# A change to a kernel

A Trainium2 kernel in Tile. Each change is traced through the code before it is run; then its result is given, and at the end why.

## The inputs

From the reference program:

~~~python
D_MODEL = 1024
BATCH = 1
SEQ = 1024
DEPTH = 1
SWA_Q_HEADS = 8
SWA_KV_HEADS = 2
SWA_GROUP = SWA_Q_HEADS // SWA_KV_HEADS
FOX_HEADS = 8
HEAD_DIM = D_MODEL // (SWA_Q_HEADS + FOX_HEADS)
D_SWA = SWA_Q_HEADS * HEAD_DIM
D_SWA_KV = SWA_KV_HEADS * HEAD_DIM
D_FOX = FOX_HEADS * HEAD_DIM
D_MIX = D_SWA + D_FOX
WINDOW = 128
BLOCK = 128
D_FF = 2816
MACARON = 0.5
ALPHA = (2.0 * DEPTH) ** 0.25
BETA = (8.0 * DEPTH) ** -0.25
LN_EPS = 1e-5
RMS_EPS = 1e-6
N_MODS = 9
IN_SPLITS = (D_SWA, D_SWA_KV, D_SWA_KV, D_FOX, D_FOX, D_FOX, FOX_HEADS)
D_IN = D_SWA + 2 * D_SWA_KV + 3 * D_FOX + FOX_HEADS
kernel_name = "hymba_swa_sink_fox_macaron_deepnorm_adaln"
_drawn_inputs = setup_inputs
def setup_inputs(seed: int = 0) -> dict:
    key = jax.random.key(seed)
    ks = jax.random.split(key, 32)
    f32 = jnp.float32
    L, D = DEPTH, D_MODEL
    nrm = lambda k, shape: jax.random.normal(k, shape, f32)
    x = nrm(ks[0], (BATCH, SEQ, D))
    c = nrm(ks[1], (BATCH, D))
    w_ada = nrm(ks[2], (L, D, N_MODS * D)) * (0.5 * D ** -0.5)
    b_ada = nrm(ks[3], (L, N_MODS * D)) * 0.01
    ffn1_w_gate = nrm(ks[4], (L, D, D_FF)) * D ** -0.5
    ffn1_w_up = nrm(ks[5], (L, D, D_FF)) * D ** -0.5
    ffn1_w_down = nrm(ks[6], (L, D_FF, D)) * (BETA * D_FF ** -0.5)
    w_q_a = nrm(ks[7], (L, D, D_SWA)) * D ** -0.5
    w_k_a = nrm(ks[8], (L, D, D_SWA_KV)) * D ** -0.5
    w_v_a = nrm(ks[9], (L, D, D_SWA_KV)) * (BETA * D ** -0.5)
    w_q_b = nrm(ks[10], (L, D, D_FOX)) * D ** -0.5
    w_k_b = nrm(ks[11], (L, D, D_FOX)) * D ** -0.5
    w_v_b = nrm(ks[12], (L, D, D_FOX)) * (BETA * D ** -0.5)
    w_f = nrm(ks[13], (L, D, FOX_HEADS)) * D ** -0.5
    w_in = jnp.concatenate([w_q_a, w_k_a, w_v_a, w_q_b, w_k_b, w_v_b, w_f], axis=-1)
    b_forget = 2.0 + 0.5 * nrm(ks[14], (L, FOX_HEADS))
    swa_sinks = 0.5 * nrm(ks[15], (L, SWA_Q_HEADS))
    grp_gain = 1.0 + 0.02 * nrm(ks[16], (L, D_MIX))
    w_out = nrm(ks[17], (L, D_MIX, D)) * (BETA * D_MIX ** -0.5)
    ffn2_w_gate = nrm(ks[18], (L, D, D_FF)) * D ** -0.5
    ffn2_w_up = nrm(ks[19], (L, D, D_FF)) * D ** -0.5
    ffn2_w_down = nrm(ks[20], (L, D_FF, D)) * (BETA * D_FF ** -0.5)
    ln1_g = 1.0 + 0.02 * nrm(ks[21], (L, D))
    ln1_b = 0.02 * nrm(ks[22], (L, D))
    ln2_g = 1.0 + 0.02 * nrm(ks[23], (L, D))
    ln2_b = 0.02 * nrm(ks[24], (L, D))
    ln3_g = 1.0 + 0.02 * nrm(ks[25], (L, D))
    ln3_b = 0.02 * nrm(ks[26], (L, D))
    return {"x": x, "c": c, "w_ada": w_ada, "b_ada": b_ada,
            "ffn1_w_gate": ffn1_w_gate, "ffn1_w_up": ffn1_w_up, "ffn1_w_down": ffn1_w_down,
            "w_in": w_in, "b_forget": b_forget, "swa_sinks": swa_sinks,
            "grp_gain": grp_gain, "w_out": w_out,
            "ffn2_w_gate": ffn2_w_gate, "ffn2_w_up": ffn2_w_up, "ffn2_w_down": ffn2_w_down,
            "ln1_g": ln1_g, "ln1_b": ln1_b, "ln2_g": ln2_g, "ln2_b": ln2_b,
            "ln3_g": ln3_g, "ln3_b": ln3_b}
def setup_inputs(seed=0):
    import zlib
    import numpy as np
    out = dict(_drawn_inputs(seed))
    spreads = {}
    factors = {'b_ada': 4.163,
     'swa_sinks': 6.107,
     'grp_gain': 16.62,
     'ln2_g': 2.862,
     'ln2_b': 2.816,
     'ln3_g': 7.774,
     'ln3_b': 7.832}
    for name, (base, spread) in spreads.items():
        noise = np.random.default_rng([zlib.crc32(name.encode()), seed]).standard_normal(out[name].shape)
        drawn = base * np.exp(spread * noise) if base else spread * noise
        out[name] = __import__('jax').numpy.asarray(drawn.astype(out[name].dtype))
    for name, factor in factors.items():
        out[name] = (out[name] * factor).astype(out[name].dtype)
    return out
~~~

## The kernel

This version passes the check below.

~~~python
import math
import concourse.bass as bass
import concourse.tile as tile
from concourse import mybir
from concourse._compat import with_exitstack
F32 = mybir.dt.float32
F32R = mybir.dt.float32r
AF = mybir.ActivationFunctionType
ALU = mybir.AluOpType
PSUM = bass.MemoryType.PSUM
DRAM = bass.MemoryType.DRAM
P = 128
D = 1024
S = 1024
HT = 512
KD = D // P
NT = S // P
DFF = 2816
NF = DFF // P
NG = NF // 2
HD = 64
NH = 8
ALPHA = 2.0 ** 0.25
LN_EPS = 1e-5
RMS_EPS = 1e-6
BIG = 1e30
QS = 1.0 / math.sqrt(HD)
NV1 = 5 * HD
NV2 = 5 * HD + NH
TAIL = 4
RING = dict(h=(14, 8192), z=(4, 4096), q=(4, 4096), w=(6, 4096), u=(6, 2048), t=(7, 2048), b=(2, 4096))
BANK = dict(mm=3, o=1, y=2, tp=2)
@with_exitstack
def layer_kernel(ctx, tc, xT, x, c, adaT, adab, wg1, wu1, wd1, wqk, wv1, wv2, bf, sinks,
                 gain, wout, wg2, wu2, wd2, lnrow, lncol, consts, albias, out):
    nc = tc.nc
    V, A, G, T, DMA = nc.vector, nc.scalar, nc.gpsimd, nc.tensor, nc.sync
    sb = ctx.enter_context(tc.tile_pool(name="sb", bufs=1))
    ps = ctx.enter_context(tc.tile_pool(name="ps", bufs=1, space=PSUM))
    dr = ctx.enter_context(tc.tile_pool(name="dr", bufs=1, space=DRAM))
    uid = [0]
    def mk(pool, shape, dt, tag, bufs):
        uid[0] += 1
        return pool.tile(shape, dt, tag=tag, name=f"{tag}_{uid[0]}", bufs=bufs)
    def st(tag, shape, dt=F32):
        assert 4 * math.prod(shape[1:]) <= RING[tag][1], (tag, shape)
        return mk(sb, shape, dt, tag, RING[tag][0])
    def const(shape, name, dt=F32):
        return sb.tile(shape, dt, tag=name, name=name, bufs=1)
    def small(shape, tag, bufs=2):
        return mk(sb, shape, F32, "s_" + tag, bufs)
    def psum(tag):
        return mk(ps, [P, HT], F32, tag, BANK[tag])
    def dram(shape, name, dt=F32):
        return dr.tile(shape, dt, tag=name, name=name, bufs=1)
    ident = const([P, P], "ident")
    upper = const([P, P], "upper")
    cmask = const([P, P], "cmask")
    ones = const([P, P], "ones")
    nhalf = const([P, 8], "nhalf")
    bcol = const([P, 72], "bcol")
    modc = const([P, 72], "modc")
    lnc = const([P, 6, KD], "lnc")
    gaincol = const([P, KD], "gaincol")
    bfb = const([P, NH], "bfb")
    sinkb = const([P, NH], "sinkb")
    nsink = const([P, NH], "nsink")
    def mod(m):
        return modc[:, m * KD:(m + 1) * KD]
    def mod_b(m):
        return bcol[:, m * KD:(m + 1) * KD]
    def split(hi, lo, src):
        A.copy(hi, src)
        V.tensor_tensor(lo, src, hi.bitcast(F32), ALU.subtract)
    def mm3(o, lh, ll, rh, rl, start, stop):
        T.matmul(o, lh, rh, start=start, stop=False)
        T.matmul(o, lh, rl, start=False, stop=False)
        T.matmul(o, ll, rh, start=False, stop=stop)
    def halves(t):
        return [t[:, :HT], t[:, HT:]]
    def htiles():
        return [st("h", [P, 4, HT], F32R) for _ in range(2)]
    silu = st("b", [P, D])
    def ada_mul(w, j):
        m = j // KD
        s = 0.125 if m in (2, 8) else 0.5
        V.tensor_tensor_reduce(w, w, silu, scale=s, scalar=bcol[:, j:j + 1], op0=ALU.mult,
                               op1=ALU.add, accum_out=modc[:, j:j + 1])
    def ada_block(m, d):
        j = m * KD + d
        w = st("q", [P, D])
        DMA.dma_start(w, adaT[j * P:(j + 1) * P, :])
        ada_mul(w, j)
    gate_row = dram([3, KD, P], "gate_row")
    def gate_store(i, m):
        pt = psum("tp")
        T.transpose(pt[:KD, :P], mod(m), ident)
        r = small([32, P], "row", 1)[:KD]
        A.copy(r, pt[:KD, :P])
        DMA.dma_start(gate_row[i], r)
    def gate_load(i):
        g = st("b", [P, D])
        DMA.dma_start(g, gate_row[i].rearrange("a b -> (a b)").partition_broadcast(P))
        return g
    def rows2(i, scale=None):
        rr = st("h", [P, 2, D])
        for q in range(2):
            DMA.dma_start(rr[:, q], lnrow[i + q].partition_broadcast(P))
            if scale is not None:
                G.tensor_scalar(rr[:, q], rr[:, q], scale, None, op0=ALU.mult)
        return [rr[:, 0], rr[:, 1]]
    def ln_stats(src):
        s6 = small([P, 2, 6], "bn", 4)
        V.bn_stats(s6[:, 0], src[:, :HT])
        V.bn_stats(s6[:, 1], src[:, HT:])
        mv = small([P, 2], "mv", 4)
        V.bn_aggr(mv, s6)
        ve = small([P, 1], "ve", 4)
        V.tensor_scalar(ve, mv[:, 1:2], LN_EPS, None, op0=ALU.add)
        rs = small([P, 1], "rs", 4)
        G.tensor_tensor(rs, ve, nhalf[:, :1], ALU.pow)
        return mv, rs
    def ln_norm(src):
        mv, rs = ln_stats(src)
        V.tensor_scalar(src, src, mv[:, 0:1], rs, op0=ALU.subtract, op1=ALU.mult)
    def fold_mod(i, msh, msc, name):
        scc = const([P, KD], name + "_sc")
        shc = const([P, KD], name + "_sh")
        V.tensor_tensor(scc, lnc[:, 2 * i], mod(msc), ALU.mult)
        V.tensor_tensor(shc, lnc[:, 2 * i + 1], mod(msc), ALU.mult)
        V.tensor_tensor(shc, shc, mod(msh), ALU.add)
        return scc, shc
    def ht_chunk(zn, m, d, dst):
        pt = psum("tp")
        for k in range(4):
            T.transpose(pt[:, k * P:(k + 1) * P], zn[k][:, d * P:(d + 1) * P], ident)
        A.activation(dst, pt, AF.Identity, bias=m[1][:, d:d + 1], scale=m[0][:, d:d + 1])
    ANAMES = ("A11", "S1", "A12", "A22", "S2", "S3", "S4")
    aT = [dram([7, NG, P, HT], f"aT{i}") for i in range(2)]
    def a_store(ai, g, a):
        def store(n, src):
            i = ANAMES.index(n)
            DMA.dma_start(aT[ai][i:i + 2, g].rearrange("q p c -> p q c"), src.rearrange("p (q c) -> p q c", q=2))
        (a11, a21), (a12, a22) = halves(a[0]), halves(a[1])
        s = st("q", [P, S])
        s4 = st("q", [P, HT])
        s2, s3 = halves(s)
        G.tensor_tensor(s3, a11, a21, ALU.subtract)
        G.tensor_tensor(a21, a21, a22, ALU.add)
        store("A11", a[0])
        G.tensor_tensor(s2, a21, a11, ALU.subtract)
        store("S2", s)
        store("A12", a[1])
        G.tensor_tensor(s4, a12, s2, ALU.subtract)
        DMA.dma_start(aT[ai][6, g], s4)
    def t_sum(n, hd, ops, d, eng):
        b11, b12 = halves(hd[d])
        b21, b22 = halves(hd[d + 4])
        if n == "T1":
            t = ops["t1", d] = st("t", [P, HT])
            eng.tensor_tensor(t, b12, b11, ALU.subtract)
        elif n == "T3":
            t = b12
            eng.tensor_tensor(t, b22, b12, ALU.subtract)
        elif n == "T2":
            t = b22
            eng.tensor_tensor(t, b22, ops["t1", d], ALU.subtract)
        else:
            t = b21
            eng.tensor_tensor(t, b21, b22, ALU.subtract)
        ops["s" + n, d] = t
    def t_split(n, ops, d):
        if n not in ops:
            ops[n] = htiles()
        split(ops[n][0][:, d], ops[n][1][:, d], ops["s" + n, d])
    ORDER = (1, 6, 2, 7, 5, 3, 4)
    ORDER0 = (1, 2, 5, 3, 6, 7, 4)
    def w_ops(w, c, order=ORDER):
        r = {}
        for i in range(2):
            for k in range(2):
                t = st("u", [P, 4 * P])
                DMA.dma_start(t, w[c + i, :, 4 * k:4 * k + 4, :].rearrange("p a b -> p (a b)"))
                r[i, k] = t
        res = {}
        def put(name, src):
            o = st("w", [P, 2, 4 * P], F32R)
            split(o[:, 0], o[:, 1], src)
            res[name] = o
        s1, s2 = st("t", [P, 4 * P]), st("t", [P, 4 * P])
        src = {1: r[0, 0], 2: r[0, 1], 3: r[0, 1], 4: r[1, 1], 5: s1, 6: s2, 7: r[1, 0]}
        for i in order:
            if i in (5, 6) and 0 not in res:
                res[0] = True
                G.tensor_tensor(s1, r[1, 0], r[1, 1], ALU.add)
                G.tensor_tensor(s2, s1, r[0, 0], ALU.subtract)
            if i == 7:
                G.tensor_tensor(r[1, 0], r[0, 0], r[1, 0], ALU.subtract)
            if i == 3:
                G.tensor_tensor(r[0, 1], r[0, 1], s2, ALU.subtract)
            put(i, src[i])
        return res
    BOP = {1: "B11", 2: "B21", 3: "B22", 4: "T4", 5: "T1", 6: "T2", 7: "T3"}
    BANKS = "y mm y o mm y mm".split()
    def product(i, wo, ops, bank):
        p = psum(bank)
        w, (bh, bl) = wo[i], ops[BOP[i]]
        for d in range(4):
            ds = slice(d * P, (d + 1) * P)
            mm3(p, w[:, 0, ds], w[:, 1, ds], bh[:, d], bl[:, d], d == 0, d == 3)
        return p
    def seven(wo, ops, use, order=ORDER):
        p = {}
        def pr(*need):
            for i in order[len(p):]:
                if all(j in p for j in need):
                    break
                p[i] = product(i, wo, ops, BANKS[len(p)])
            return p[need[0]]
        p1 = st("t", [P, HT])
        A.copy(p1, pr(1))
        if order[1] == 2:
            c11 = st("t", [P, HT])
            V.tensor_tensor(c11, pr(2), p1, ALU.add)
            use(0, 0, c11)
        u2 = st("t", [P, HT])
        V.tensor_tensor(u2, pr(6), p1, ALU.add)
        if order[1] != 2:
            V.tensor_tensor(p1, pr(2), p1, ALU.add)
            use(0, 0, p1)
        u3 = st("t", [P, HT])
        V.tensor_tensor(u3, pr(7), u2, ALU.add)
        V.tensor_tensor(u2, pr(5), u2, ALU.add)
        c22 = st("t", [P, HT])
        V.tensor_tensor(c22, pr(5), u3, ALU.add)
        use(1, 1, c22)
        V.tensor_tensor(u2, pr(3), u2, ALU.add)
        use(0, 1, u2)
        V.tensor_tensor(u3, pr(4), u3, ALU.add)
        use(1, 0, u3)
    def gu_group(g, wg, wu, ops, wo_g, ai, after_g, order):
        a = [st("z", [P, S]) for _ in range(2)]
        def use_gate(j, hf, t):
            s = halves(a[j])[hf]
            A.activation(s, t, AF.Tanh, scale=0.5)
            V.scalar_tensor_tensor(s, s, 1.0, t, op0=ALU.add, op1=ALU.mult)
        def use_up(j, hf, t):
            s = halves(a[j])[hf]
            V.tensor_tensor(s, s, t, ALU.mult)
        wo_u = w_ops(wu, 2 * g, order)
        seven(wo_g, ops, use_gate, order)
        nxt = after_g()
        seven(wo_u, ops, use_up, order)
        a_store(ai, g, a)
        return nxt
    def gate_up(wg, wu, ops, ai, g0, wo, order, hook=None):
        for g in range(g0, NG):
            wo = gu_group(g, wg, wu, ops, wo, ai, (lambda: w_ops(wg, 2 * g + 2)) if g + 1 < NG else (lambda: None),
                          order if g == g0 else ORDER)
            if hook:
                hook(g)
    DOWN = (("A11", "B11"), ("A12", "B21"), ("S4", "B22"), ("S2", "T2"), ("S1", "T1"), ("S3", "T3"), ("A22", "T4"))
    PBANKS = ("y y mm mm", "mm o y y", "mm mm mm o")
    def down(ai, wd, gate, alpha, load, steps_a, tail=TAIL):
        cols = [slice(0, HT), slice(HT, D)]
        raw = {}
        mixed = {}
        sums = {}
        def home(kind, g):
            if g < 8:
                if g % 4 == 0:
                    raw[kind, g // 4] = st("h", [P, 4, HT])
                t = raw[kind, g // 4][:, g % 4]
            else:
                if g not in mixed:
                    mixed[g] = st("h", [P, 4, HT])
                t = mixed[g][:, ("B11", "B21", "B22", "B12").index(kind)]
            i, j = int(kind[1]) - 1, int(kind[2]) - 1
            DMA.dma_start(t, wd[(2 * g + i) * P:(2 * g + i + 1) * P, cols[j]])
            raw[kind, 0, g] = t
            return t
        def weight(kind, g):
            if kind in ("B11", "B21", "B22"):
                return home(kind, g)
            if kind == "T2":
                b12 = home("B12", g)
                b11, b21, b22 = (raw[k, 0, g] for k in ("B11", "B21", "B22"))
                G.tensor_tensor(b11, b12, b11, ALU.subtract)
                t = st("t", [P, HT])
                V.tensor_tensor(t, b22, b11, ALU.subtract)
                G.tensor_tensor(b21, t, b21, ALU.subtract)
                return t
            if kind == "T1":
                b12 = raw["B12", 0, g]
                G.tensor_tensor(b12, raw["B22", 0, g], b12, ALU.subtract)
            return raw[{"T1": "B11", "T3": "B12", "T4": "B21"}[kind], 0, g]
        def operands(an, bn, g, ring):
            if ring == "h":
                t = st("h", [P, 2, 2, HT], F32R)
                a, w = t[:, 0], t[:, 1]
            else:
                a, w = (st(q, [P, 2, HT], F32R) for q in (ring[0], ring[-1]))
            r = st("u", [P, HT])
            DMA.dma_start(r, aT[ai][ANAMES.index(an), g])
            split(a[:, 0], a[:, 1], r)
            split(w[:, 0], w[:, 1], weight(bn, g))
            return a, w
        def stash():
            return st("h", [P, 4, HT])
        def add_to(xt, k, n, s):
            y = xt[k][:, cols[n]]
            G.tensor_tensor(s, s, gate[:, cols[n]], ALU.mult)
            V.scalar_tensor_tensor(y, y, alpha, s, op0=ALU.mult, op1=ALU.add)
        def late_c12(k):
            V.tensor_tensor(x3[:, k], x3[:, k], u4[:, k], ALU.add)
            add_to(xs[0], k, 1, x3[:, k])
        todo = []
        xs = []
        for i, (an, bn) in enumerate(DOWN):
            banks = [psum(q) for q in PBANKS[i % 3].split()]
            def mul(a, w, g, k):
                mm3(banks[k], a[:, 0, k * P:(k + 1) * P], a[:, 1, k * P:(k + 1) * P], w[:, 0], w[:, 1],
                    g == 0, g == NG - 1)
            tl = tail if i == 6 else 1
            for g in range(NG - tl):
                a, w = operands(an, bn, g, "zw" if i < 4 else "w" if i < 5 or g % 2 else "h")
                for k in range(4):
                    mul(a, w, g, k)
                if (i, g) in ((0, 6), (4, 0)):
                    xs.append(load(i // 4))
                if todo:
                    for f in todo.pop(0):
                        f()
            aw = [operands(an, bn, g, "h" if i == 6 else "w") for g in range(NG - tl, NG)]
            if i in (0, 1, 2, 4):
                new = stash()
                if i == 0:
                    x1 = new
                elif i == 1:
                    x2 = new
                elif i == 2:
                    x3 = new
                else:
                    u4 = new
            for k in range(4):
                for j in range(tl):
                    mul(*aw[j], NG - tl + j, k)
                b = banks[k]
                if i in (0, 2):
                    A.copy(new[:, k], b)
                elif i in (1, 4):
                    V.tensor_tensor(new[:, k], x1[:, k], b, ALU.add)
                elif i == 3:
                    V.tensor_tensor(x1[:, k], x1[:, k], b, ALU.add)
                elif i == 5:
                    V.tensor_tensor(u4[:, k], u4[:, k], b, ALU.add)
                    V.tensor_tensor(x1[:, k], x1[:, k], b, ALU.add)
                else:
                    s = xs[1][k][:, cols[0]]
                    V.tensor_tensor(b, b, gate[:, cols[0]], ALU.mult)
                    V.tensor_tensor(s, s, b, ALU.subtract)
            if i == 1:
                todo = [[lambda k=k: add_to(xs[0], k, 0, x2[:, k])] for k in range(4)]
            elif i == 4:
                todo = [[lambda k=k: late_c12(k)] for k in range(4)] + steps_a(xs[0])
            elif i == 5:
                z = [[lambda k=k, n=n: add_to(xs[1], k, n, (x1, u4)[n][:, k])] for n in range(2) for k in range(4)]
                for j in range(8):
                    if j < len(todo):
                        todo[j] = z[j] + todo[j]
                    else:
                        todo.append(z[j])
        while todo:
            for f in todo.pop(0):
                f()
        return xs[1]
    for n in range(2):
        cs = slice(n * HT, (n + 1) * HT)
        DMA.dma_start(silu[:, cs], c[0, cs].partition_broadcast(P))
        th = st("t", [P, HT])
        A.activation(th, silu[:, cs], AF.Tanh, scale=0.5)
        V.scalar_tensor_tensor(silu[:, cs], th, 1.0, silu[:, cs], op0=ALU.add, op1=ALU.mult)
    DMA.dma_start(bcol, adab)
    for m in (1, 4, 7, 2, 5, 8):
        V.tensor_scalar(mod_b(m), mod_b(m), 1.0, 0.25 if m in (2, 8) else 1.0, op0=ALU.add, op1=ALU.mult)
    def weight_std(w, c, tag):
        res = []
        full = None if tag == "t" else [st(tag, [P, KD, P], F32R) for _ in range(2)]
        for k in range(2):
            r = st("u", [P, 4, P])
            DMA.dma_start(r, w[c, :, 4 * k:4 * k + 4, :])
            if full:
                hi, lo = (f[:, 4 * k:4 * k + 4] for f in full)
            else:
                hi, lo = (st(tag, [P, 4, P], F32R) for _ in range(2))
            split(hi, lo, r)
            res += [(hi[:, d], lo[:, d]) for d in range(4)]
        return res
    def start_ffn1():
        ops = {}
        hd = []
        blk = {}
        w0 = w1 = None
        p0 = [[psum("mm"), psum("mm")], [psum("mm"), psum("o")]]
        p1 = [[psum("y"), psum("y")], [psum("tp"), psum("tp")]]
        for d in range(KD):
            w = st("h", [P, 2, D])
            for m in range(2):
                j = m * KD + d
                DMA.dma_start(w[:, m], adaT[j * P:(j + 1) * P, :])
                ada_mul(w[:, m], j)
            t = st("z" if d < 4 else "q", [P, S])
            hd.append(t)
            DMA.dma_start(t, xT[d * P:(d + 1) * P, :])
            if d == 0:
                w0 = [weight_std(wg1, 0, "w"), weight_std(wu1, 0, "w")]
            G.tensor_scalar(t, t, modc[:, KD + d:KD + d + 1], modc[:, d:d + 1], op0=ALU.mult, op1=ALU.add)
            if d % 4 == 0:
                for hf in range(2):
                    blk[d // 4, hf] = htiles()
            for hf in range(2):
                hi, lo = blk[d // 4, hf]
                split(hi[:, d % 4], lo[:, d % 4], halves(t)[hf])
            if d == 0:
                w1 = [weight_std(wg1, 1, "w"), weight_std(wu1, 1, "t")]
            for w, p in ((w0, p0), (w1, p1)):
                for q in range(2):
                    for hf in range(2):
                        hi, lo = blk[d // 4, hf]
                        mm3(p[q][hf], w[q][d][0], w[q][d][1], hi[:, d % 4], lo[:, d % 4], d == 0, d == KD - 1)
            if d >= 4:
                for n in ("T1", "T3", "T2", "T4"):
                    t_sum(n, hd, ops, d - 4, G)
                for n in ("T1", "T2"):
                    t_split(n, ops, d - 4)
        ops["B11"], ops["B21"], ops["B22"] = blk[0, 0], blk[1, 0], blk[1, 1]
        for n in ("T3", "T4"):
            for d in range(4):
                t_split(n, ops, d)
        wo = w_ops(wg1, 2)
        a = [st("z", [P, S]) for _ in range(2)]
        for j, p in enumerate((p0, p1)):
            for hf in range(2):
                t = halves(a[j])[hf]
                A.activation(t, p[0][hf], AF.Tanh, scale=0.5)
                V.scalar_tensor_tensor(t, t, 1.0, p[0][hf], op0=ALU.add, op1=ALU.mult)
                V.tensor_tensor(t, t, p[1][hf], ALU.mult)
        a_store(0, 0, a)
        return ops, wo
    ops1, wo1 = start_ffn1()
    DMA.dma_start(ident, consts[0])
    DMA.dma_start(upper, consts[1])
    DMA.dma_start(cmask, consts[2])
    DMA.dma_start(lnc, lncol)
    DMA.dma_start(gaincol, gain)
    DMA.dma_start(bfb, bf[0].partition_broadcast(P))
    DMA.dma_start(sinkb, sinks[0].partition_broadcast(P))
    V.memset(ones, 1.0)
    V.memset(nhalf, -0.5)
    V.tensor_scalar(nsink, sinkb, -1.0, None, op0=ALU.mult)
    rest = [(m, d) for m in range(2, 9) for d in range(KD)]
    def hook1(g):
        for _ in range(6):
            if rest:
                m, d = rest.pop(0)
                ada_block(m, d)
                if d == KD - 1 and m in (2, 5, 8):
                    gate_store((2, 5, 8).index(m), m)
    gate_up(wg1, wu1, ops1, 0, 1, wo1, ORDER, hook1)
    xpark = [dram([S, D], f"xpark{i}") for i in range(2)]
    def tok(t):
        return slice(t * P, (t + 1) * P)
    def load_x1(hf):
        r = []
        for k in range(4):
            zt = st("qz"[hf], [P, D])
            DMA.dma_start(zt, x[tok(hf * 4 + k), :])
            r.append(zt)
        return r
    def affine(zt, rows):
        V.tensor_tensor(zt, zt, rows[0], ALU.mult)
        V.tensor_tensor(zt, zt, rows[1], ALU.add)
    def ln_steps(zt, hf, m, park, dst, split_to, rows=None):
        def norm(k):
            ln_norm(zt[k])
            if rows is None:
                keep(k)
        def keep(k):
            if rows is not None:
                affine(zt[k], rows)
            DMA.dma_start(park[tok(hf * 4 + k), :], zt[k])
        def chunk(d):
            t = dst(d)
            ht_chunk(zt, m, d, t)
            split_to(d, t)
        r = [lambda k=k: norm(k) for k in range(4)] + [lambda d=d: chunk(d) for d in range(KD)]
        return r if rows is None else r + [lambda k=k: keep(k) for k in range(4)]
    def run_all(steps):
        for s in steps:
            s()
    h2 = {0: [], 1: []}
    def h2_split(hf):
        def f(d, t):
            if d % 4 == 0:
                h2[hf].append(htiles())
            hi, lo = h2[hf][d // 4]
            if d % 2:
                A.copy(hi[:, d % 4], t)
            else:
                V.tensor_copy(hi[:, d % 4], t)
            V.tensor_tensor(lo[:, d % 4], t, hi[:, d % 4].bitcast(F32), ALU.subtract)
        return f
    def h2c(hf, d):
        hi, lo = h2[hf][d // 4]
        return hi[:, d % 4], lo[:, d % 4]
    def t_tile(d):
        return st("t", [P, HT])
    mod2 = fold_mod(0, 3, 4, "m2")
    r1 = []
    def steps1(z):
        r1.extend(rows2(0, ALPHA))
        s = ln_steps(z, 0, mod2, xpark[0], t_tile, h2_split(0), r1)
        return [[f] for f in s[:4]] + [[]] * 3 + [[f] for f in s[4:]]
    xb = down(0, wd1, gate_load(0), ALPHA, load_x1,
              steps1)
    vd = dram([10, S, P], "vd")
    fz = const([P, NT, NH], "fz")
    def wv_load(src, ncol):
        r = []
        for d0, nk in ((0, 3), (3, 3), (6, 2)):
            w = st("h", [P, 2, nk, ncol], F32R)
            for k in range(nk):
                s = st("u", [P, ncol])
                DMA.dma_start(s, src[:, d0 + k, :])
                split(w[:, 0, k], w[:, 1, k], s)
                r.append((w[:, 0, k], w[:, 1, k]))
        return r
    wva = wv_load(wv1, NV1)
    wvb = wv_load(wv2, NV2)
    run_all(ln_steps(xb, 1, mod2, xpark[0], t_tile, h2_split(1), r1))
    for hf in range(2):
        for pz, (w, ncol) in enumerate(((wva, NV1), (wvb, NV2))):
            for k in range(4):
                t = hf * 4 + k
                p = psum("mm")
                for d in range(KD):
                    hi, lo = h2c(hf, d)
                    mm3(p[:, :ncol], hi[:, k * P:(k + 1) * P], lo[:, k * P:(k + 1) * P],
                        w[d][0], w[d][1], d == 0, d == KD - 1)
                vs = st("w", [P, 5, P], F32R)
                pv = p[:, :5 * HD].rearrange("p (h c) -> p h c", h=5)
                A.copy(vs[:, :, :HD], pv)
                V.tensor_tensor(vs[:, :, HD:], pv, vs[:, :, :HD].bitcast(F32), ALU.subtract)
                DMA.dma_start(vd[pz * 5:pz * 5 + 5, tok(t), :].rearrange("h t c -> t h c"), vs.bitcast(F32))
                if pz:
                    V.tensor_tensor(fz[:, t], p[:, 5 * HD:NV2], bfb, ALU.add)
    fa, fw, fl = (st("t", [P, NT, NH]) for _ in range(3))
    def flat(t):
        return t.rearrange("p a b -> p (a b)")
    V.scalar_tensor_tensor(fa, fz, -1.0, fz, op0=ALU.mult, op1=ALU.max)
    A.activation(fa, fa, AF.Exp, scale=-1.0)
    V.tensor_scalar(fw, fa, 1.0, None, op0=ALU.add)
    A.activation(fl, fw, AF.Ln)
    V.scalar_tensor_tensor(fa, fw, -1.0, fa, op0=ALU.add, op1=ALU.subtract)
    V.reciprocal(fw, fw)
    V.tensor_tensor(fa, fa, fw, ALU.mult)
    V.tensor_tensor(fl, fl, fa, ALU.subtract)
    V.tensor_scalar(fz, fz, 0.0, None, op0=ALU.min)
    V.tensor_tensor(fl, fz, fl, ALU.subtract)
    pc = psum("tp")
    T.matmul(pc[:, :64], upper, flat(fl), start=True, stop=True)
    V.tensor_copy(flat(fw), pc[:, :64])
    pc = psum("tp")
    T.matmul(pc[:, :64], ones, flat(fl), start=True, stop=True)
    V.tensor_copy(flat(fz), pc[:, :64])
    for t in range(1, NT):
        V.tensor_tensor(fw[:, t], fw[:, t], fz[:, t - 1], ALU.add)
        if t + 1 < NT:
            V.tensor_tensor(fz[:, t], fz[:, t], fz[:, t - 1], ALU.add)
    pc = psum("tp")
    T.transpose(pc[:64, :P], flat(fw), ident)
    cum_sb = st("t", [64, P])
    A.copy(cum_sb, pc[:64, :P])
    cum_d = dram([NT, NH, P], "cum_d")
    DMA.dma_start(cum_d.rearrange("a b c -> (a b) c"), cum_sb)
    qkd = [dram([2, P, S], f"qkd{i}") for i in range(13)]
    order = [4, 0, 1, 2, 3, 5, 9, 6, 10, 7, 11, 8, 12]
    wpre = []
    def proj():
        if not wpre:
            wpre.append(weight_std(wqk, order[0], "w"))
        ci = order.pop(0)
        if order:
            wpre.append(weight_std(wqk, order[0], "w"))
        w = wpre.pop(0)
        isq = ci < 4 or 5 <= ci < 9
        for hf in range(2):
            p = psum("y")
            for d in range(KD):
                bh, bl = h2c(hf, d)
                mm3(p, w[d][0], w[d][1], bh, bl, d == 0, d == KD - 1)
            s = st("w", [P, 2, HT], F32R)
            if isq:
                A.mul(s[:, 0], p, -QS)
                V.scalar_tensor_tensor(s[:, 1], p, -QS, s[:, 0].bitcast(F32), op0=ALU.mult, op1=ALU.subtract)
            else:
                A.copy(s[:, 0], p)
                V.tensor_tensor(s[:, 1], p, s[:, 0].bitcast(F32), ALU.subtract)
            DMA.dma_start(qkd[ci][:, :, hf * HT:(hf + 1) * HT].rearrange("q p c -> p q c"), s.bitcast(F32))
    def q_stack(ci, e, tag):
        s = st(tag, [P, S], F32R)
        for q in range(2):
            DMA.dma_start(s[q * HD:(q + 1) * HD].bitcast(F32), qkd[ci][q, e * HD:(e + 1) * HD, :])
        return s
    def k_stack(ci, e, tag):
        r = []
        for q in range(2):
            s = st(tag, [P, S], F32R)
            for i in range(2):
                DMA.dma_start(s[i * HD:(i + 1) * HD].bitcast(F32), qkd[ci][q, e * HD:(e + 1) * HD, :])
            r.append(s)
        return r
    def v_load(h0):
        v = st("h", [P, NT, 2, P], F32R)
        for e in range(2):
            DMA.dma_start(v[:, :, e].bitcast(F32), vd[h0 + e].rearrange("(t p) c -> p t c", p=P))
        return v
    rd_d = [dram([n, NT, P], f"rd{i}") for i, n in enumerate((4, 4, 2, 2, 2, 2))]
    ond = [dram([P, S], f"ond{i}") for i in range(8)]
    def recip_rows(den, n, dst):
        V.reciprocal(den, den)
        pt = psum("tp")
        T.transpose(pt[:n, :P], den, ident)
        r = small([32, P], "row", 1)[:n]
        A.copy(r, pt[:n, :P])
        DMA.dma_start(dst.rearrange("a b c -> (a b) c"), r)
    def normalise(on, src, ssq, rt):
        for e in range(2):
            DMA.dma_start(rt[e * HD:(e + 1) * HD, :],
                          src[e].rearrange("a b -> (a b)").partition_broadcast(HD))
        V.tensor_tensor(on, on, rt, ALU.mult)
        G.tensor_tensor(rt, on, on, ALU.mult)
        G.tensor_tensor(ssq, ssq, rt, ALU.add)
    def grp_rstd(ssq, name):
        r = const([P, NT], name)
        pt = psum("tp")
        for t in range(NT):
            T.matmul(pt[:, t:t + 1], ssq[:, tok(t)], ones[:, :1], start=True, stop=True)
        V.tensor_scalar(r, pt[:, :NT], 1.0 / 512, RMS_EPS, op0=ALU.mult, op1=ALU.add)
        G.tensor_tensor(r, r, nhalf[:, :NT], ALU.pow)
        return r
    def half_rows(e):
        return slice(e * HD, (e + 1) * HD), slice((1 - e) * HD, (2 - e) * HD)
    for _ in range(5):
        proj()
    va = v_load(8)
    ssq_a = st("b", [P, S])
    G.memset(ssq_a, 0.0)
    def swa_group(g):
        if g == 0:
            ks = k_stack(4, g, "z")
            qs = [q_stack(2 * g + hh // 2, hh % 2, "zzqq"[hh]) for hh in range(4)]
        else:
            ks = k_stack(4, g, "q")
            qs = [q_stack(2 * g + hh // 2, hh % 2, "z") for hh in range(4)]
        ab = st("b", [P, 4, 256])
        DMA.dma_start(ab, albias[4 * g:4 * g + 4].rearrange("h p k -> p h k"))
        on = st("h", [P, 2, S])
        mneg = small([P, 4, NT], "mneg")
        den = small([P, 4, NT], "den4")
        spt = None
        for i in range(NT):
            if i % 2 == 0:
                spt = st("h", [P, 2, 4, 256])
            sp = spt[:, i % 2]
            k0 = max(i - 1, 0) * P
            c0 = P if i == 0 else 0
            w = 256 - c0
            for hp in range(2):
                pp = psum("mm")
                for e in range(2):
                    o = pp[:, e * 256:(e + 1) * 256]
                    q = qs[2 * hp + e][:, tok(i)]
                    T.matmul(o, q, ks[0][:, k0:k0 + 256], start=True, stop=False)
                    T.matmul(o, q, ks[1][:, k0:k0 + 256], start=False, stop=True)
                for e in range(2):
                    hh = 2 * hp + e
                    V.tensor_tensor_reduce(sp[:, hh, c0:], pp[:, e * 256:e * 256 + w], ab[:, hh, c0:], scale=1.0,
                                           scalar=nsink[:, 4 * g + hh:4 * g + hh + 1], op0=ALU.add, op1=ALU.min,
                                           accum_out=mneg[:, hh, i:i + 1])
                    A.activation(sp[:, hh, c0:], sp[:, hh, c0:], AF.Exp, bias=mneg[:, hh, i:i + 1], scale=-1.0,
                                 accum_out=den[:, hh, i:i + 1])
            po = psum("o")
            js = [1] if i == 0 else [0, 1]
            for jj in js:
                pt = psum("tp")
                for hh in range(4):
                    T.transpose(pt[:, tok(hh)], sp[:, hh, jj * P:(jj + 1) * P], ident)
                ph, pl = st("t", [P, HT], F32R), st("t", [P, HT], F32R)
                split(ph, pl, pt)
                vt = va[:, i - 1 + jj, g]
                T.matmul(po, vt, ph, start=jj == js[0], stop=False)
                T.matmul(po, vt, pl, start=False, stop=jj == 1)
            t = st("t", [P, 2, P])
            pv = po.rearrange("p (b e c) -> p b e c", b=2, e=2)
            for e in range(2):
                own, oth = half_rows(e)
                A.copy(t[own], pv[oth, :, e])
                V.tensor_tensor(on[own, :, tok(i)], pv[own, :, e], t[own], ALU.add)
        es = small([P, 4, NT], "es")
        for hh in range(4):
            A.activation(es[:, hh], mneg[:, hh], AF.Exp, bias=sinkb[:, 4 * g + hh:4 * g + hh + 1], scale=1.0)
        V.tensor_tensor(den, den, es, ALU.add)
        recip_rows(flat(den), 4 * NT, rd_d[g])
        rt = st("h", [P, 2, S])
        for pp in range(2):
            normalise(on[:, pp], rd_d[g][2 * pp:2 * pp + 2], ssq_a, rt[:, pp])
            DMA.dma_start(ond[2 * g + pp], on[:, pp])
    def fox_pair(pr, ssq, keep):
        vp = v_load(2 * pr)
        onr = st("h", [P, 2, S])
        on, rt = onr[:, 0], onr[:, 1]
        den = small([P, 2, NT], "den2")
        for e in range(2):
            own, oth = half_rows(e)
            ring = "zq"[e]
            qs = q_stack(5 + pr, e, ring)
            ks = k_stack(9 + pr, e, ring)
            cb = st(ring, [P, S])
            DMA.dma_start(cb.rearrange("p (a b) -> p a b", a=NT), cum_d[:, 2 * pr + e, :].partition_broadcast(P))
            for q0 in (4, 0):
                if q0:
                    sa, sc = st("h", [P, 2, S]), st("h", [P, 2, S])
                    sps = {7: sa[:, 0], 6: sa[:, 1], 5: sc[:, 0], 4: sc[:, 1]}
                else:
                    sa = st("h", [P, 4, HT])
                    sps = {i: sa[:, i] for i in range(4)}
                for i in range(q0 + 3, q0 - 1, -1):
                    V.tensor_tensor(cb[:, tok(i)], cb[:, tok(i)], cmask, ALU.add)
                    L = (i + 1) * P
                    if L <= 512:
                        segs = [(0, L)]
                    elif L == 640:
                        segs = [(0, 384), (384, 256)]
                    else:
                        segs = [(0, 512), (512, L - 512)]
                    sp = sps[i]
                    m = None
                    for k0, w in segs:
                        pp = psum("mm")
                        wm = max(w, 256)
                        q = qs[:, tok(i)]
                        T.matmul(pp[:, :wm], q, ks[0][:, k0:k0 + wm], start=True, stop=False)
                        T.matmul(pp[:, :wm], q, ks[1][:, k0:k0 + wm], start=False, stop=True)
                        mn = small([P, 1], "mneg1", 8)
                        V.tensor_tensor_reduce(sp[:, k0:k0 + w], pp[:, :w], cb[:, k0:k0 + w], scale=1.0,
                                               scalar=3e38 if m is None else m, op0=ALU.add, op1=ALU.min,
                                               accum_out=mn)
                        m = mn
                    A.activation(sp[:, :L], sp[:, :L], AF.Exp, bias=m, scale=-1.0, accum_out=den[:, e, i:i + 1])
                po = psum("o")
                for j in range(q0 + 4):
                    i0 = max(j, q0)
                    c0 = (i0 - q0) * P
                    pt = psum("tp")
                    for i in range(i0, q0 + 4):
                        T.transpose(pt[:, tok(i - q0)], sps[i][:, tok(j)], ident)
                    ph, pl = st("t", [P, HT], F32R), st("t", [P, HT], F32R)
                    split(ph[:, c0:], pl[:, c0:], pt[:, c0:])
                    vt = vp[:, j, e]
                    T.matmul(po[:, c0:], vt, ph[:, c0:], start=j == 0, stop=False)
                    T.matmul(po[:, c0:], vt, pl[:, c0:], start=False, stop=j == q0 + 3)
                t = st("t", [P, HT])
                A.copy(t[own], po[oth])
                V.tensor_tensor(on[own, q0 * P:q0 * P + HT], po[own], t[own], ALU.add)
        recip_rows(flat(den), 2 * NT, rd_d[2 + pr])
        normalise(on, rd_d[2 + pr], ssq, rt)
        if keep:
            return on
        DMA.dma_start(ond[4 + pr], on)
    swa_group(0)
    swa_group(1)
    ssq_b = st("b", [P, S])
    G.memset(ssq_b, 0.0)
    for _ in range(4):
        proj()
    rA = grp_rstd(ssq_a, "rA")
    fox_pair(0, ssq_b, False)
    for _ in range(2):
        proj()
    fox_pair(1, ssq_b, False)
    for _ in range(2):
        proj()
    fox_pair(2, ssq_b, False)
    g2b = gate_load(1)
    def load_o(pair, src=None):
        o = st("h", [P, 2, S], F32R)
        if src is None:
            for n in range(2):
                r = st("u", [P, HT])
                DMA.dma_start(r, ond[pair][:, n * HT:(n + 1) * HT])
                split(o[:, 0, n * HT:(n + 1) * HT], o[:, 1, n * HT:(n + 1) * HT], r)
        else:
            split(o[:, 0], o[:, 1], src)
        return o
    def out_w(k, n):
        cs = slice(n * HT, (n + 1) * HT)
        r = st("u", [P, HT])
        DMA.dma_start(r, wout[k * P:(k + 1) * P, cs])
        V.scalar_tensor_tensor(r, r, gaincol[:, k:k + 1], g2b[:, cs], op0=ALU.mult, op1=ALU.mult)
        w = st("w", [P, 2, HT], F32R)
        split(w[:, 0], w[:, 1], r)
        return w
    def out_unit(os, ws, rst, t, n):
        p = psum("y")
        for j in range(4):
            mm3(p, os[j][:, 0, tok(t)], os[j][:, 1, tok(t)], ws[j][:, 0], ws[j][:, 1], j == 0, j == 3)
        zs = z2[t][:, n * HT:(n + 1) * HT]
        V.scalar_tensor_tensor(zs, p, rst[:, t:t + 1], zs, op0=ALU.mult, op1=ALU.add)
    oa = [load_o(pr) for pr in range(4)]
    z2 = []
    for t in range(0, NT, 2):
        zz = st("h", [P, 2, D])
        for q in range(2):
            DMA.dma_start(zz[:, q], xpark[0][tok(t + q), :])
            z2.append(zz[:, q])
    on_last = fox_pair(3, ssq_b, True)
    for n in range(2):
        ws = [out_w(k, n) for k in range(4)]
        for t in range(NT):
            out_unit(oa, ws, rA, t, n)
    rB = grp_rstd(ssq_b, "rB")
    ob = [load_o(4 + pr) for pr in range(3)] + [load_o(7, on_last)]
    mod3 = fold_mod(1, 6, 7, "m3")
    hd = []
    ops2 = {}
    def h3_dst(hf):
        def f(d):
            if hf == 0:
                hd.append(st("z" if d < 4 else "q", [P, S]))
            return halves(hd[d])[hf]
        return f
    def h3_split(hf):
        def f(d, t):
            n = "B%d%d" % (d // 4 + 1, hf + 1)
            if n == "B12":
                return
            if d % 4 == 0:
                ops2[n] = htiles()
            split(ops2[n][0][:, d % 4], ops2[n][1][:, d % 4], t)
        return f
    ws = [out_w(4 + k, 0) for k in range(4)]
    for t in range(NT):
        out_unit(ob, ws, rB, t, 0)
    ws = [out_w(4 + k, 1) for k in range(4)]
    for k in range(4):
        out_unit(ob, ws, rB, k, 1)
    run_all(ln_steps(z2[:4], 0, mod3, xpark[1], h3_dst(0), h3_split(0)))
    for k in range(4):
        out_unit(ob, ws, rB, 4 + k, 1)
    wo2 = w_ops(wg2, 0, ORDER0)
    steps = ln_steps(z2[4:], 1, mod3, xpark[1], h3_dst(1), h3_split(1))
    run_all(steps[:8])
    for d in range(4):
        t_sum("T1", hd, ops2, d, V if d % 2 else G)
        t_split("T1", ops2, d)
    run_all(steps[8:])
    for d in range(4):
        t_sum("T3", hd, ops2, d, G)
        t_sum("T2", hd, ops2, d, V)
        t_split("T2", ops2, d)
        t_sum("T4", hd, ops2, d, G)
    for n in ("T3", "T4"):
        for d in range(4):
            t_split(n, ops2, d)
    gate_up(wg2, wu2, ops2, 1, 0, wo2, ORDER0)
    r2 = []
    def load_x2(hf):
        if not r2:
            r2.extend(rows2(2, ALPHA))
        zs = [st("qz"[hf], [P, D]) for _ in range(4)]
        for k in range(4):
            DMA.dma_start(zs[k], xpark[1][tok(hf * 4 + k), :])
            affine(zs[k], r2)
        return zs
    r3 = []
    def final(zt, hf):
        def f(k):
            if not r3:
                r3.extend(rows2(4))
            mv, rs = ln_stats(zt[k])
            nb = small([P, 1], "nb")
            V.scalar_tensor_tensor(nb, mv[:, 0:1], -1.0, rs, op0=ALU.mult, op1=ALU.mult)
            last = (hf, k) == (1, 3)
            for n in range(2):
                cs = slice(n * HT, (n + 1) * HT)
                y = zt[k][:, cs]
                A.activation(y, y, AF.Identity, bias=nb, scale=rs)
                V.tensor_tensor(y, y, r3[0][:, cs], ALU.mult)
                (V if last else G).tensor_tensor(y, y, r3[1][:, cs], ALU.add)
                if last:
                    DMA.dma_start(out[tok(hf * 4 + k), cs], y)
            if not last:
                DMA.dma_start(out[tok(hf * 4 + k), :], zt[k])
        return [lambda k=k: f(k) for k in range(4)]
    xb = down(1, wd2, gate_load(2), 1.0, load_x2, lambda z: [[f] for f in final(z, 0)], 6)
    run_all(final(xb, 1))
def _layout(inp):
    import numpy as np
    g = {k: np.asarray(v) for k, v in inp.items()}
    ca = np.ascontiguousarray
    def kxm(w):
        n = w.shape[1] // P
        return ca(w.reshape(KD, P, n, P).transpose(2, 1, 0, 3))
    def col(v):
        return ca(v.reshape(-1, P).T)
    w_in = g["w_in"][0]
    o = {}
    o["xT"] = ca(g["x"][0].T)
    o["x"] = ca(g["x"][0])
    o["c"] = ca(g["c"])
    o["adaT"] = ca(g["w_ada"][0].T)
    o["adab"] = col(g["b_ada"][0])
    o["wg1"], o["wu1"], o["wd1"] = kxm(g["ffn1_w_gate"][0]), kxm(g["ffn1_w_up"][0]), ca(g["ffn1_w_down"][0])
    o["wqk"] = kxm(np.concatenate([w_in[:, 0:640], w_in[:, 768:1792]], axis=1))
    vb, va, f = w_in[:, 1792:2304], w_in[:, 640:768], w_in[:, 2304:2312]
    o["wv1"] = ca(vb[:, :NV1].reshape(KD, P, NV1).transpose(1, 0, 2))
    o["wv2"] = ca(np.concatenate([vb[:, NV1:], va, f], axis=1).reshape(KD, P, NV2).transpose(1, 0, 2))
    o["bf"], o["sinks"] = ca(g["b_forget"]), ca(g["swa_sinks"])
    o["gain"] = col(g["grp_gain"][0])
    o["wout"] = ca(g["w_out"][0])
    o["wg2"], o["wu2"], o["wd2"] = kxm(g["ffn2_w_gate"][0]), kxm(g["ffn2_w_up"][0]), ca(g["ffn2_w_down"][0])
    ln = [g[k][0] for k in ("ln1_g", "ln1_b", "ln2_g", "ln2_b", "ln3_g", "ln3_b")]
    o["lnrow"] = ca(np.stack(ln))
    o["lncol"] = ca(np.stack([col(v) for v in ln], axis=1))
    r = np.arange(P)
    f32 = np.float32
    o["consts"] = np.stack([np.eye(P, dtype=f32), (r[:, None] <= r[None, :]).astype(f32),
                            np.where(r[None, :] > r[:, None], f32(BIG), f32(0)).astype(f32)])
    kp = np.arange(2 * P) - P
    dist = r[:, None] - kp[None, :]
    slopes = np.exp2(-np.arange(1, NH + 1, dtype=f32))
    bias = slopes[:, None, None] * dist.astype(f32)
    o["albias"] = ca(np.where((dist >= 0) & (dist < P), bias, f32(BIG)).astype(f32))
    return o
def kernel(**inputs):
    import concourse.bacc as _bacc
    from concourse.bass_utils import run_bass_kernel_spmd as _run
    arrays = _layout(inputs)
    nc = _bacc.Bacc("TRN2", target_bir_lowering=False, num_devices=1)
    args = [nc.dram_tensor("in_" + k, a.shape, mybir.dt.from_np(a.dtype), kind="ExternalInput").ap()
            for k, a in arrays.items()]
    args.append(nc.dram_tensor("out_0", (S, D), F32, kind="ExternalOutput").ap())
    with tile.TileContext(nc) as tc:
        layer_kernel(tc, *args)
    r = _run(nc, [{"in_" + k: a for k, a in arrays.items()}], core_ids=[0])
    return r.results[0]["out_0"].reshape(1, S, D)
~~~

## The check

Each version is built for the chip and then run in the instruction-level simulator with its race detector on. The run must end, and the outputs must be finite and agree with the reference within bounds. A version can fail by a data race, a semaphore race, a deadlock, NaN or inf, wrong values, a read of memory that it has not written, or a refusal by the build. The simulator fills memory that was never written with NaN and refuses most reads of bytes that still belong to an earlier tile. Tile gives a tile its slot at its first write; tiles of one tag take their slots in the order in which the code first writes them, while other ready work may be reordered; a deadlock over slots is found when the kernel is built.

## Change 1, to the kernel above

~~~diff
--- before.py
+++ after.py
@@ -142,8 +142,8 @@
             i = ANAMES.index(n)
             DMA.dma_start(aT[ai][i:i + 2, g].rearrange("q p c -> p q c"), src.rearrange("p (q c) -> p q c", q=2))
         (a11, a21), (a12, a22) = halves(a[0]), halves(a[1])
-        s = st("q", [P, S])
-        s4 = st("q", [P, HT])
+        s = st("b", [P, S])
+        s4 = st("t", [P, HT])
         s2, s3 = halves(s)
         G.tensor_tensor(s3, a11, a21, ALU.subtract)
         G.tensor_tensor(a21, a21, a22, ALU.add)
@@ -238,7 +238,7 @@
         use(0, 1, u2)
         V.tensor_tensor(u3, pr(4), u3, ALU.add)
         use(1, 0, u3)
-    def gu_group(g, wg, wu, ops, wo_g, ai, after_g, order):
+    def gu_group(g, wg, wu, ops, wo_g, ai, after_g, order, prev):
         a = [st("z", [P, S]) for _ in range(2)]
         def use_gate(j, hf, t):
             s = halves(a[j])[hf]
@@ -249,16 +249,18 @@
             V.tensor_tensor(s, s, t, ALU.mult)
         wo_u = w_ops(wu, 2 * g, order)
         seven(wo_g, ops, use_gate, order)
+        if prev:
+            a_store(ai, g - 1, prev)
         nxt = after_g()
         seven(wo_u, ops, use_up, order)
-        a_store(ai, g, a)
-        return nxt
-    def gate_up(wg, wu, ops, ai, g0, wo, order, hook=None):
+        return nxt, a
+    def gate_up(wg, wu, ops, ai, g0, wo, order, hook=None, a=None):
         for g in range(g0, NG):
-            wo = gu_group(g, wg, wu, ops, wo, ai, (lambda: w_ops(wg, 2 * g + 2)) if g + 1 < NG else (lambda: None),
-                          order if g == g0 else ORDER)
+            wo, a = gu_group(g, wg, wu, ops, wo, ai, (lambda: w_ops(wg, 2 * g + 2)) if g + 1 < NG else (lambda: None),
+                             order if g == g0 else ORDER, a)
             if hook:
                 hook(g)
+        a_store(ai, NG - 1, a)
     DOWN = (("A11", "B11"), ("A12", "B21"), ("S4", "B22"), ("S2", "T2"), ("S1", "T1"), ("S3", "T3"), ("A22", "T4"))
     PBANKS = ("y y mm mm", "mm o y y", "mm mm mm o")
     def down(ai, wd, gate, alpha, load, steps_a, tail=TAIL):
@@ -445,9 +447,8 @@
                 A.activation(t, p[0][hf], AF.Tanh, scale=0.5)
                 V.scalar_tensor_tensor(t, t, 1.0, p[0][hf], op0=ALU.add, op1=ALU.mult)
                 V.tensor_tensor(t, t, p[1][hf], ALU.mult)
-        a_store(0, 0, a)
-        return ops, wo
-    ops1, wo1 = start_ffn1()
+        return ops, wo, a
+    ops1, wo1, a1 = start_ffn1()
     DMA.dma_start(ident, consts[0])
     DMA.dma_start(upper, consts[1])
     DMA.dma_start(cmask, consts[2])
@@ -459,14 +460,18 @@
     V.memset(nhalf, -0.5)
     V.tensor_scalar(nsink, sinkb, -1.0, None, op0=ALU.mult)
     rest = [(m, d) for m in range(2, 9) for d in range(KD)]
+    rows_due = []
     def hook1(g):
+        while rows_due:
+            gate_store(*rows_due.pop(0))
         for _ in range(6):
             if rest:
                 m, d = rest.pop(0)
                 ada_block(m, d)
                 if d == KD - 1 and m in (2, 5, 8):
-                    gate_store((2, 5, 8).index(m), m)
-    gate_up(wg1, wu1, ops1, 0, 1, wo1, ORDER, hook1)
+                    rows_due.append(((2, 5, 8).index(m), m))
+    gate_up(wg1, wu1, ops1, 0, 1, wo1, ORDER, hook1, a1)
+    hook1(NG)
     xpark = [dram([S, D], f"xpark{i}") for i in range(2)]
     def tok(t):
         return slice(t * P, (t + 1) * P)
~~~

### Trace

1. The diff by hunk.
 - `a_store`: `s` moves from ring q to ring b, and `s4` from q to t.
 - `gu_group`: new argument `prev`. `a_store(ai, g - 1, prev)` sits between the two `seven` calls, and `a` is returned.
 - `gate_up`: carries `a` from trip to trip and stores group `NG - 1` after the loop.
 - `start_ffn1`: no longer stores group 0; it returns `a`.
 - `hook1`: `gate_store` goes through `rows_due` one hook later, with an extra `hook1(NG)`.

2. Sizes. `s` is [128, 1024] F32, 4096 bytes, equal to b's slot. `s4` is [128, 512], 2048 bytes, equal to t's slot. The rings keep their totals, so no space is added. The operands stay F32 in SBUF on GpSimd, which is legal there.

3. Coverage of aT.
 - FFN1: `start_ffn1` fills group 0 and passes it as `a1`. At g=1, `prev` is a(0) and the index is 0. At g=2, a(1) goes to index 1. At g=10, a(9) goes to 9. After the loop a(10) goes to 10.
 - FFN2 starts at g0=0 with `a=None`, so `if prev` skips once. g=1 stores 0, and the last call stores 10.
 - All eleven groups are written in both, and every `down` read of `aT` comes later in the code as a tracked read of a DRAM tile. The in-place `G.tensor_tensor(a21, a21, a22, ALU.add)` touches only the finished `prev`, never the `a` being filled.

4. Ring z has 4 slots and each group takes 2. Could a group need a slot whose store comes later? In FFN1 hd[0..3] hold all four until the T3 splits, which precede a(0). Then a(0) and a(1) fill the ring. a(2) is first written in `use_gate` of g=2 and needs a(0), whose store stands in g=1. a(10) needs a(8), stored in g=9. Each waiter needs only code already behind it. In FFN2 a(0) waits on hd[0..3], as the preceding splits release them; a(2) again waits on a store in g=1. The ring closes exactly full.

5. Ring b has 2 slots, and `silu = st("b", [P, D])` lives until the last `ada_mul`. Does `s` rotate into silu's slot and lock up? Under strict rotation, the sequence silu, gate row 0, ssq_a, ab(0), ab(1) in the passing kernel would put ab(1) on ssq_a's slot. Yet ssq_a is still updated in `normalise` after ab(1) is used; that could never build. So slots come from a free pool, as the allocator is described.
 - - In FFN1, then, while silu lives, `s` uses the one slot beside it. Its release needs `store("S2", s)` and the `s4` subtraction, both in the same `a_store`. The next `s` merely waits for that DMA.

6. The other b tenants. 56 ada blocks run six per hook from g=1; nine hooks do 54, and g=10 does the last two, so silu ends there. `gate_load(0)` comes after the final store and finds a slot once silu or the last `s` is gone; none of those readers depends on it. Before FFN2, ssq_a ends at `rA`, ssq_b at `rB`, and g2b at the last `out_w`, all earlier than `gate_up(wg2, ...)`. `gate_load(2)` follows the last store.

7. Ring t has 7 slots. The first writes in one ordinary trip run: s1,s2 of `wo_u`; p1,u2,u3,c22 of gate; `s4`; s1,s2 of the next gate weights; p1,u2,u3,c22 of up. Can `s4` block behind a tile that needs something after `s4`?
 - The delicate holder is s1 of `wo_u`. Ring w has 6 slots for 7 weights, so some puts wait on products. `ORDER` puts 5 at the fifth place, so that put is the 12th w tile counting `wo_g`. It needs the sixth gate weight free, which a gate product gives. No up product is needed, so s1 is released before `s4` matters. s2 is last read by put 6 and by the `i == 3` subtraction; the latter sits before put 3's slot wait.
 - The seventh put of `wo_u` does wait for the first up product, but its source is `r[1, 1]` from ring u, so it holds no t slot.
 - p1, u2, u3 and c22 are released by the gate uses. Two plus four plus `s4` is seven in any case.

8. The reverse question: later t tiles cannot be written before `s4`, so `s4` must always become ready. It needs `prev` (finished in the preceding trip), `s2` in b (step 5) and a t slot (step 7). Its DMA then frees it. Neither up's p1 nor the next gate's s1 is an input. No cycle arises.

9. The t corner cases. FFN2's first group uses `ORDER0`, with c11 added: two plus five is seven, and there `prev` is None, so no `s4` joins it. In FFN1's start, weight_std's four t tiles and the T1 tiles are consumed before; the group-0 `s4` now falls in g=1 after gate. The trailing `a_store(ai, NG - 1, a)` has no live weights behind it.

10. Ring q loses tenants only: hd[4..7], ada tiles and the loads remain. Nothing new waits there.

11. `hook1`. m=2 completes at block index 7, in hook g=2, and is stored at g=3. m=5 is index 31, in hook g=6, stored at g=7. m=8 is index 55, in hook g=10, stored by `hook1(NG)` with `rest` empty. `mod(m)` is not rewritten between. `gate_load(0)`, the first reader of `gate_row`, follows all three. `ident` is loaded before `gate_up`. The row tile has one buffer and is freed by each DMA. Are the modulation columns needed sooner elsewhere? `fold_mod` reads `modc` itself, not the rows, and comes after.

12. Data ordering: every moved instruction accesses pool tiles, so Tile tracks the read and write pairs through SBUF and DRAM and generates the semaphores. Arithmetic and its order within `a_store` are unaltered, so values match.

13. Weighing: no fault found. The riskiest new access is `s4` in a t ring filled to seven; it closes because s1 and s2 of `wo_u` are released by gate products alone. Next is `s` beside the long-lived silu, closed by free-pool allocation. The forecast is that the version builds, runs to the end and agrees with the reference.

Verdict before the run: it passes the check (chance of passing: 88 in 100).

### Result

The version passed the check.

## Why change 1 passed

A near version produced NaN or inf:

~~~text
NonfiniteError: gate_row_76 has 131072 nan elements, 100%
~~~

From that version to this one:

~~~diff
--- before.py
+++ after.py
@@ -472,4 +472,5 @@
                     rows_due.append(((2, 5, 8).index(m), m))
     gate_up(wg1, wu1, ops1, 0, 1, wo1, ORDER, hook1, a1)
+    hook1(NG)
     xpark = [dram([S, D], f"xpark{i}") for i in range(2)]
     def tok(t):
~~~

The weakest place is the delayed gate store. `hook1` now empties `rows_due` at its start and appends at its end, so a pair queued in the last trip has no later trip to store it. `rest` holds 56 blocks and each hook takes six. Hooks g=1 to g=9 take 54, and g=10 takes the last two, which complete m=8. The pair `(2, 8)` is therefore queued by the final trip of `gate_up`. The added `hook1(NG)` runs the `while rows_due` loop once more, with `rest` empty, and writes `gate_row[2]`.

The near version lacks exactly that line. Nothing then writes `gate_row[2]`, and `gate_load(2)` broadcasts a row that still holds the simulator's NaN fill. The message's 131072 NaN elements match the load of that row: 128 partitions times 1024 columns, all of them. That the named access is `gate_load(2)` is likely, since the message names only the tile. Rows 0 and 1 are queued at g=2 and g=6 and stored at g=3 and g=7 in both versions.

The deciding rule, that the simulator fills memory that was never written with NaN, comes from the stated check. The moved `a_store` calls cover groups 0 to 10, and the new b and t tenants fit: the run ended without a deadlock.

On a chip. No chip run of this version is shown, and a pass in the simulator leaves that open.

The trace in hindsight. The forecast was right. Step 11 decided it: it placed m=8 at block index 55 in hook g=10 and named `hook1(NG)` as its store, the one line by which the near version differs. The final step ranked `s4` and `s` as the riskiest accesses and left this drain out, though step 11 had closed it. Step 5 inferred free-pool slots from the life of `ssq_a` past `ab`; the pass fits that inference without proving it. The pass settles, for the build and the simulator, the doubts of steps 4 to 9 about rings z, b and t.

To carry over. When a change queues work for the next trip of a loop, find the trip that queues the last item and check that a drain after the loop runs before the first reader.
